# A change to a kernel

A Trainium2 kernel in raw Bass. Each change is traced through the code before it is run; then its result is given, and at the end why.

## The inputs

From the reference program:

~~~python
D_MODEL = 1024
BATCH = 1
SEQ = 128
DEPTH = 2
DEC_BATCH = 1
DEC_SEQ = 256
PAST_LEN = 128
GRID_W = 64
N_EVEN = (DEPTH + 1) // 2
N_ODD = DEPTH // 2
NA_HEADS = 8
NA_HD = 64
NA_W = NA_HEADS * NA_HD
NA_WIN_R = 8
NA_WIN_C = 16
FN_GROUPS = 4
FN_GW = 128
FN_W = FN_GROUPS * FN_GW
MIX0_IN = 3 * NA_W + FN_W
MIX0_OUT = NA_W + FN_W
HG_HEADS = 8
HG_DK = 128
HG_DV = 128
HG_KW = HG_HEADS * HG_DK
HG_VW = HG_HEADS * HG_DV
MIX1_IN = 3 * HG_KW + 2 * HG_VW
HG_CHUNK = 32
D_FF = 2816
N_SUB = 3
N_MOD = 3 * N_SUB
Q_BLOCK = 128
EPS = 1e-6
kernel_name = 'hybrid_natten_fnet_hgrn2_prefix_step'
_drawn_inputs = setup_inputs
def setup_inputs(seed: int = 0) -> dict:
    key = jax.random.key(seed)
    ks = jax.random.split(key, 20)
    nrm = lambda k, shape, s: jax.random.normal(k, shape, jnp.float32) * s
    return {
        'x_prompt': nrm(ks[0], (BATCH, SEQ, D_MODEL), 1.0),
        'x_sample': nrm(ks[1], (DEC_BATCH, DEC_SEQ, D_MODEL), 1.0),
        'cache_k': nrm(ks[2], (DEC_BATCH, N_EVEN, PAST_LEN, NA_HEADS, NA_HD), 1.0),
        'cache_v': nrm(ks[3], (DEC_BATCH, N_EVEN, PAST_LEN, NA_HEADS, NA_HD), 1.0),
        'state_hgrn': nrm(ks[4], (DEC_BATCH, N_ODD, 2, HG_HEADS, HG_DK, HG_DV), 0.5),
        'c': nrm(ks[5], (DEC_BATCH, D_MODEL), 1.0),
        'c_ctx': nrm(ks[6], (D_MODEL,), 1.0),
        'ada_w': nrm(ks[7], (DEPTH, D_MODEL, N_MOD * D_MODEL), 0.5 * D_MODEL ** -0.5),
        'ada_b': nrm(ks[8], (DEPTH, N_MOD * D_MODEL), 0.01),
        'norm_g': 1.0 + nrm(ks[9], (DEPTH, N_SUB, D_MODEL), 0.01),
        'ffn_w1': nrm(ks[10], (DEPTH, 2, D_MODEL, 2 * D_FF), D_MODEL ** -0.5),
        'ffn_w2': nrm(ks[11], (DEPTH, 2, D_FF, D_MODEL), D_FF ** -0.5),
        'mix0_w_in': nrm(ks[12], (N_EVEN, D_MODEL, MIX0_IN), D_MODEL ** -0.5),
        'mix0_w_out': nrm(ks[13], (N_EVEN, MIX0_OUT, D_MODEL), MIX0_OUT ** -0.5),
        'na_rpb': nrm(ks[14], (N_EVEN, NA_HEADS, 2 * NA_WIN_R - 1, 2 * NA_WIN_C - 1), 0.02),
        'mix1_w_in': nrm(ks[15], (N_ODD, D_MODEL, MIX1_IN), D_MODEL ** -0.5),
        'mix1_w_out': nrm(ks[16], (N_ODD, HG_VW, D_MODEL), HG_VW ** -0.5),
        'hg_lb_logits': nrm(ks[17], (DEPTH, 2, HG_KW), 1.0),
        'hg_norm_g': 1.0 + nrm(ks[18], (N_ODD, HG_DV), 0.01),
        'norm_f': 1.0 + nrm(ks[19], (D_MODEL,), 0.01),
    }
def setup_inputs(seed=0):
    import zlib
    import numpy as np
    out = dict(_drawn_inputs(seed))
    spreads = {}
    factors = {'cache_k': 3.006, 'norm_g': 5.409, 'na_rpb': 21.652, 'hg_norm_g': 54.905, 'norm_f': 31.187}
    for name, (base, spread) in spreads.items():
        noise = np.random.default_rng([zlib.crc32(name.encode()), seed]).standard_normal(out[name].shape)
        drawn = base * np.exp(spread * noise) if base else spread * noise
        out[name] = __import__('jax').numpy.asarray(drawn.astype(out[name].dtype))
    for name, factor in factors.items():
        out[name] = (out[name] * factor).astype(out[name].dtype)
    return out
~~~

## The kernel

This version passes the check below. Parts that the changes do not touch are left out, as marked.

~~~python
from contextlib import ExitStack
import numpy as np
import concourse.bass as bass
from concourse import mybir
F32 = mybir.dt.float32
F32R = mybir.dt.float32r
ALU = mybir.AluOpType
ACT = mybir.ActivationFunctionType
AX = mybir.AxisListType.X
P = 128
D = 1024
KT = D // P
# ... lines 13 to 18 stand in the diff
FT = DFF // P
HALF = FT // 2
NMOD = 9
GRID_W, ROWS = 64, 4
HEADS, HD = 8, 64
# ... lines 24 to 26 left out
SLOTS = 6
HG_HEADS = 8
# ... lines 29 to 41 left out
BW = P // COL_GROUPS
# ... lines 43 to 82 left out
STAGES = [("ffn", 0, 0), ("mix0", 0, 1), ("ffn", 0, 2), ("ffn", 1, 0), ("mix1", 1, 1), ("ffn", 1, 2)]
N_CHUNKS = {"ffn": FT + 2 * KT, "mix0": 12, "mix1": 24}
# ... lines 85 to 100 left out
BASE = [sum(N_CHUNKS[k] for k, _, _ in STAGES[:s]) for s in range(len(STAGES) + 1)]
def chunk_size(n):
    for s, (kind, _, _) in enumerate(STAGES):
        if BASE[s] <= n < BASE[s + 1]:
            return HALF * P if kind == "ffn" and n - BASE[s] >= FT else KT * 256
    return 0
def build(nc, x_prompt, x_sample, cache_k, cache_v, state_hgrn, c, c_ctx, ada_w, ada_b, norm_g,
# ... lines 108 to 110 left out
    n_stages = len(STAGES)
    total_chunks = BASE[n_stages]
    with ExitStack() as ctx:
        def sb(name, shape, dt=F32, stack=ctx):
            return stack.enter_context(nc.sbuf_tensor(name, shape, dt))
        def sem(name):
            return ctx.enter_context(nc.semaphore(name))
        ps = [ctx.enter_context(nc.psum_tensor(f"bank{i}", [P, 512], F32)) for i in range(8)]
        w_raw = [sb(f"w_raw{i}", [P, KT * 256]) for i in range(2)]
# ... lines 120 to 128 stand in the diff
        ada = [sb(f"ada{i}", [P, KT // 2, 256]) for i in range(2)]
        acc = sb("acc", [P, 2, 256])
        asum = sb("asum", [P, 4])
        cst = sb("cst", [P, C_KEEP])
        vrow = sb("vrow", [P, 2, P])
        vt = sb("vt", [P, 2 * P])
        cond = sb("cond", [P, KT, 32])
        prm = sb("prm", [P, DEPTH * NMOD * KT, 2])
        mod_a = sb("mod_a", [P, KT, 2])
        hgate = sb("hgate", [P, KT, 2])
        rr = sb("rr", [P, 2 * TB])
        warm = sb("warm", [P, 1])
        lb = sb("lb", [P, 6, 2 * HG_HEADS])
        same = sb("same", [P, IN_BLOCK, BW], mybir.dt.uint8)
        gg_base = nc.sbuf_base
        gg = sb("gg", [P, FT, 2, T], F32R)
# ... lines 145 to 147 left out
        silu_a = [sb(f"silu_a{i}", [P, T]) for i in range(2)]
        g_raw = [sb(f"g_raw{i}", [P, T]) for i in range(2)]
        rbs = sb("rbs", [P, T])
        sab = sb("sab", [P, 2, 2, 2])
# ... lines 152 to 159 left out
        vtok = at("vtok", [P, TB, NAW])
        fT = at("fT", [P, 4, T])
        bias = at("bias", [P, HEADS, SLOTS, GRID_W])
# ... lines 163 to 173 left out
        ab = xf[:, :, :].rearrange("p k t -> p (k t)").rearrange("p (b g c) -> p b g c", b=TB, g=4)
# ... lines 175 to 215 left out
        s_used = sem("w_used")
# ... lines 217 to 238 left out
        s_ms = sem("mean_ready")
        s_rs = sem("root_ready")
# ... lines 241 to 243 left out
        s_xs = sem("x_of_prompt_scaled")
        s_mod = sem("mod_ready")
        s_mh = sem("raw_hi_ready")
        s_ml = sem("raw_lo_ready")
# ... lines 248 to 253 stand in the diff
        s_sa = sem("silu_ready")
        s_gm = sem("g_ready")
        s_gh = sem("gh_ready")
        s_gl = sem("gl_ready")
# ... lines 258 to 312 left out
        RAW_ENTRY = {s: i for i, s in enumerate([s for s in range(1, n_stages) if STAGES[s][0] == "ffn"])}
# ... lines 314 to 347 left out
        def both_ways(t, h, at, lv):
            w = 1 << lv
            first = t[:, 0, h, at:at + BW]
# ... lines 351 to 369 left out
        def _(sp):
# ... lines 371 to 404 left out
            def load_mix0():
                sp.wait_ge(s_used, BASE[1])
# ... lines 407 to 409 left out
                for half in range(2):
                    for head in range(HEADS):
# ... lines 412 to 414 left out
                        sp.dma_start(bias[half * GRID_W:(half + 1) * GRID_W, head, :, :], src).then_inc(s_rpb, 16)
# ... lines 416 to 425 left out
            for s, (kind, layer, j) in enumerate(STAGES):
                n0 = BASE[s]
                if kind == "ffn":
                    w1, w2 = ffn_w1[layer, j // 2], ffn_w2[layer, j // 2]
                    first = 1 if s == 0 else 0
# ... lines 431 to 461 left out
        def _(pool):
# ... lines 463 to 475 left out
            def load_pairs(s):
                first, end = pair_at[s] + 1, min(pair_at[s] + n_pairs[s] + 1, n_all)
# ... lines 478 to 500 left out
            def block_products(pair):
# ... lines 502 to 506 left out
                for lv in range(LEVELS):
                    for d in range(2):
                        t = block_total(pair, d, lv).rearrange("p (n two) -> p n two", two=2)
                        ins = nc.gpsimd.tensor_tensor(block_total(pair, d, lv + 1), t[:, :, 0], t[:, :, 1], ALU.mult)
                    ins.then_inc(s_tot, 1)
                    pool.wait_ge(s_tot, LEVELS * pair + lv + 1)
            for s in range(2, n_stages):
                if STAGES[s][0] == "ffn":
# ... lines 515 to 524 left out
        def _(act):
            def split_hi(n, half_n, slot, size):
                act.wait_ge(s_raw[slot], 32 * half_n + 32)
                nc.scalar.activation(w_hi[slot][:, 0:size], w_raw[slot][:, 0:size], ACT.Copy).then_inc(s_hi, 1)
# ... lines 529 to 533 left out
            nc.scalar.activation(lb[:, 1:3, :], lb[:, 1:3, :], ACT.Exp).then_inc(s_lbe, 1)
            def squares(m, a, b):
                for k in range(a, b):
                    if m and k == KT - 1:
                        act.wait_ge(s_xg, m)
                        nc.scalar.activation(xf[:, k, 0:NP_], x[:, k, 0:NP_], ACT.Square)
                        act.wait_ge(s_x, 8 * m + k + 1)
                        nc.scalar.activation(xf[:, k, NP_:T], x[:, k, NP_:T], ACT.Square).then_inc(s_sq, 1)
# ... lines 542 to 548 stand in the diff
                    act.wait_ge(s_mod, m + 2)
                    nc.scalar.activation(xh[:, :, T:TX], prm[:, prm_tile(m, 0):prm_tile(m, 0) + KT, :], ACT.Copy)
                act.wait_ge(s_x, 8 * m + k + 1)
                for cnd, a, b in GROUPS:
                    last = nc.scalar.activation(xh[:, k, a:b], x[:, k, a:b], ACT.Copy, scale=mod_a[:, k, cnd:cnd + 1])
                last.then_inc(s_mh, 1)
            def raw_tiles(m, a, b):
                for k in range(a, b):
                    squares(m, k, k + 1)
                    if m in RAW_ENTRY:
                        raw_hi(m, k)
            def shifted(m, k):
                for cnd, a, b in GROUPS:
                    last = nc.scalar.activation(xh[:, k, a:b], xf[:, k, a:b], ACT.Identity,
# ... lines 563 to 575 stand in the diff
                if m in RAW_ENTRY:
                    raw_norm(m)
                    return
                if m == 0:
                    squares(0, 0, KT - 1)
                squares(m, KT - 1, KT)
                act.wait_ge(s_ms, m + 1)
                nc.scalar.activation(rr[:, :], ps[6][:, 0:2 * TB], ACT.Sqrt, bias=lb[:, 5, 0:1]).then_inc(s_rs, 1)
                if m == n_stages:
                    return
                if m:
                    act.wait_ge(s_used, BASE[m])
                    n = BASE[m] + 1
                    split_hi(n, n // 2, n % 2, chunk_size(n))
                for k in range(KT):
                    if m == 0 and k % 4 == 0:
                        if k:
                            split_hi(0, 0, 0, chunk_size(0))
                        act.wait_ge(s_ada, 4 + k)
                    for cnd, a, b in GROUPS:
# ... lines 596 to 599 left out
                        last = nc.scalar.activation(xh[:, k, a:b], xf[:, k, a:b], ACT.Identity,
                                                    bias=prm[:, prm_tile(m, 0) + k, cnd:cnd + 1])
                    last.then_inc(s_xh, 1)
                if m == 0:
                    split_hi(1, 0, 1, chunk_size(1))
            def ffn(s):
                n0, g0 = BASE[s], gh0[s]
                def w1_tile(cc, slot, cbase, size):
                    n = n0 + cc
                    act.wait_ge(s_used, n + 1)
                    nc.scalar.activation(silu_a[slot][:, :], ps[2 * slot][:, 0:T], ACT.Silu).then_inc(s_sa, 1)
                    split_hi(n + 2, n0 // 2 + cbase + 1, slot, size)
                    act.wait_ge(s_gm, g0 + cc + 1)
                    nc.scalar.activation(gg[:, bass.ds(cc, 1), 0, :].rearrange("p a t -> p (a t)"),
                                         g_raw[slot][:, :], ACT.Copy).then_inc(s_gh, 1)
# ... lines 615 to 620 stand in the diff
                                                        bias=sab[:, slot, 0, cnd:cnd + 1])
                        last.then_inc(s_sa, 1)
                    def next_weights(slot):
                        act.wait_ge(s_used, n0 + slot + 1)
                        split_hi(n0 + slot + 2, n0 // 2 + 1, slot, KT * 256)
                    def gated_hi(slot):
                        act.wait_ge(s_gm, g0 + slot + 1)
                        nc.scalar.activation(gg[:, slot, 0, :], g_raw[slot][:, :], ACT.Copy).then_inc(s_gh, 1)
                    def normed_hi(k):
                        act.wait_ge(s_xr, 8 * m + k + 1)
                        if k < KT - 1:
                            act.wait_ge(s_xrd, (KT - 1) * RAW_ENTRY[s] + k + 1)
                        else:
                            act.wait_ge(s_used, n0 + 2)
                        shifted(m, k)
                    next_weights(0)
                    raw_silu(0)
# ... lines 638 to 650 stand in the diff
                with act.Fori(1 if s in RAW_ENTRY else 0, FT // 2 - 1) as i:
                    for slot in range(2):
                        w1_tile(2 * i + slot, slot, i, KT * 256)
                for slot in range(2):
                    w1_tile(FT - 2 + slot, slot, FT // 2 - 1, HALF * P)
                def w2_next(d):
                    for half in range(2):
                        n = n0 + FT + 2 * d + half
                        act.wait_ge(s_used, n + 1)
                        split_hi(n + 2, (n0 + FT) // 2 + d + 1, half, HALF * P)
                if s + 1 in RAW_ENTRY:
                    for d in range(KT - 1):
                        w2_next(d)
                        if d:
                            raw_tiles(s + 1, d - 1, d)
                    raw_tiles(s + 1, KT - 2, KT - 1)
                    act.wait_ge(s_used, BASE[s + 1] - 1)
                    next_hi(BASE[s + 1] - 2)
# ... lines 669 to 671 left out
                if s == n_stages - 1:
                    for k in range(KT - 1):
                        squares(s + 1, k, k + 1)
                        nc.scalar.activation(z[:, k, :], x[:, k, :], ACT.Copy,
                                             scale=vt[:, V_NF + k:V_NF + k + 1]).then_inc(s_z, 1)
                    return
                squares(s + 1, 0, KT - 1)
                act.wait_ge(s_used, BASE[s + 1] - 1)
                next_hi(BASE[s + 1] - 2)
            def next_hi(n):
                if n + 1 not in BASE:
                    split_hi(n + 2, n // 2 + 1, n % 2, chunk_size(n + 2))
            def mix0(s):
                n0 = BASE[s]
                def copy_chunk(i):
                    act.wait_ge(s_used, n0 + i + 1)
                    b0, b1 = ps[2 * (i % 2)], ps[2 * (i % 2) + 1]
                    part, half = MIX0_ORDER[i]
                    if part == 2:
                        nc.scalar.activation(vtok[:, 0:2, half * 256:half * 256 + 256],
                                             b0[:, :].rearrange("p (b n) -> p b n", b=2), ACT.Copy)
                        last = nc.scalar.activation(vtok[:, 2, half * 256:half * 256 + 256], b1[:, 0:256], ACT.Copy)
# ... lines 694 to 699 left out
                    else:
                        dst = (None, kT, None, fT)[part]
                        nc.scalar.activation(dst[:, 2 * half, :], b0[:, 0:T], ACT.Copy)
                        last = nc.scalar.activation(dst[:, 2 * half + 1, :], b1[:, 0:T], ACT.Copy)
                    last.then_inc(s_pj, 1)
                def unit(t):
                    if 0 < t <= 24:
# ... lines 707 to 711 left out
                        nc.scalar.activation(probT[u % 2][:, 0:width], turned[:, 0:width], ACT.Copy).then_inc(s_pt, 1)
                    if t < 24:
# ... lines 714 to 717 left out
                        nc.scalar.activation(prob[t % 3][:, 0:width], scored[:, 0:width], ACT.Exp,
                                             bias=smax[:, t:t + 1], accum_out=ssum[:, t:t + 1]).then_inc(s_exp, 1)
                    if t >= 7 and t % 6 == 1:
                        pair = t // 6 - 1
                        act.wait_ge(s_pv, 6 * pair + 6)
                        nc.scalar.activation(gg[:, pair, 0, :], summed[:, 0:T], ACT.Copy).then_inc(s_ath, 1)
                def fourier_hi(g):
                    act.wait_ge(s_fo, 6 + g + 1)
                    nc.scalar.activation(gg[:, 4 + g, 0, :], ps[(6 + g) % 4][:, 0:T], ACT.Copy).then_inc(s_foh, 1)
# ... lines 727 to 740 left out
                fourier_hi(3)
                for t in range(21, 26):
                    unit(t)
                act.wait_ge(s_pj, pj0[s] + 8)
# ... lines 745 to 750 stand in the diff
                    raw_tiles(s + 1, 2 * i, 2 * i + 2)
                act.wait_ge(s_cache_out, 32)
                raw_tiles(s + 1, KT - 2, KT - 1)
            def mix1(s):
                n0 = BASE[s]
                def copy_chunk(i):
# ... lines 757 to 760 left out
                    act.wait_ge(s_used, n + 1)
                    if part == 4 and pair:
                        act.wait_ge(s_yg, 2 * pair)
                    if part == 3:
                        nc.scalar.activation(hv[b][:, 0:2, :], bank[0][:, :].rearrange("p (b n) -> p b n", b=2), ACT.Copy)
                        last = nc.scalar.activation(hv[b][:, 2, :], bank[1][:, 0:256], ACT.Copy)
                    else:
                        for h2 in range(2):
                            z = bank[h2][:, 0:T]
                            if part == 0:
                                last = nc.scalar.activation(hq[b][:, h2, :], z, ACT.Copy)
# ... lines 772 to 782 left out
                def decays(i):
                    pair, part = HG_ORDER[i]
                    b = pair % 2
                    if part in (1, 2):
                        d = part - 1
                        act.wait_ge(s_pj, pj0[s] + i + 1)
                        for h2 in range(2):
                            cc = d * HG_HEADS + 2 * pair + h2
                            f, k = hp_[b][:, d, h2, :], hk[b][:, d, h2, :]
                            nc.scalar.activation(f, f, ACT.Identity, bias=lb[:, 3, cc:cc + 1], scale=lb[:, 4, cc:cc + 1])
                            last = nc.scalar.activation(k, k, ACT.Copy, scale=lb[:, 4, cc:cc + 1])
# ... lines 794 to 808 left out
                def far_blocks(pair):
                    if pair:
                        act.wait_ge(s_ud, 2 * pair)
                    for h in range(2):
                        g = fill_no[pair, "far", h]
                        act.wait_ge(s_gb, g + 1)
                        nc.scalar.activation(amat[:, h, :], fill_bank(g)[:, 0:T], ACT.Copy).then_inc(s_ga, 1)
# ... lines 816 to 822 left out
                def turned(pair):
                    for h in range(2):
# ... lines 825 to 828 left out
                        nc.scalar.activation(ktok[h][:, :, :].rearrange("p a k -> p (a k)"), fill_bank(g)[:, :],
                                             ACT.Copy).then_inc(s_ga, 1)
                def summed(pair):
                    for h in range(2):
                        g = fill_no[pair, "values", h]
                        act.wait_ge(s_gb, g + 1)
                        nc.scalar.activation(sfin[h][:, :, :],
                                             fill_bank(g)[:, :].rearrange("p (d e v) -> p d e v", d=2, e=2)[:, :, 0, :],
                                             ACT.Copy).then_inc(s_ga, 1)
# ... lines 838 to 844 left out
                def rooted(pair):
                    for h in range(2):
                        g = fill_no[pair, "mean", h]
                        act.wait_ge(s_gb, g + 1)
                        nc.scalar.activation(orr[h][:, :], fill_bank(g)[:, 0:T], ACT.Sqrt,
                                             bias=lb[:, 5, 0:1]).then_inc(s_ga, 1)
                def y_hi(pair):
                    for h in range(2):
                        head = 2 * pair + h
                        act.wait_ge(s_yg, head + 1)
                        nc.scalar.activation(yh[:, head, :], yn[:, head, :], ACT.Copy).then_inc(s_oh, 1)
# ... lines 856 to 889 left out
                for slot in s_sfo:
                    act.wait_ge(slot, 32 * 4)
                for i in range(3):
                    act.wait_ge(s_used, n0 + 20 + i + 1)
# ... lines 894 to 899 stand in the diff
                {"ffn": ffn, "mix0": mix0, "mix1": mix1}[kind](s)
            norm(n_stages)
            act.wait_ge(s_ri, n_stages + 1)
            for f, (half, tb) in enumerate(PIECES):
                if f not in BY_VECTOR:
                    act.wait_ge(s_yT, half + 1)
                    nc.scalar.activation(y_piece(f), y_bank(f)[:, :], ACT.Copy,
                                         scale=rr[:, 2 * tb:2 * tb + 1]).then_inc(s_ya, 1)
        @block.vector
        def _(dve):
# ... lines 910 to 914 left out
            def split_lo(n, slot, size):
                dve.wait_ge(s_hi, n + 1)
                nc.vector.tensor_tensor(w_lo[slot][:, 0:size], w_raw[slot][:, 0:size],
                                        w_hi[slot][:, 0:size].bitcast(F32), ALU.subtract).then_inc(s_lo, 1)
# ... lines 919 to 922 left out
            def ada_half(p, half, s, first=False):
                at = p - PAIRS_FIRST - rows_before[s]
                if half == 0 and not first:
                    dve.wait_ge(s_adaT, at)
                dve.wait_ge(s_adaw[half], 16 * (p - PAIRS_FIRST) + 16)
                for k in range(KT // 2):
# ... lines 929 to 931 left out
                    for cnd in range(2):
                        scalar = cond[:, at_k, cnd:cnd + 1]
                        if at_k == 0:
                            ins = nc.vector.tensor_scalar(acc[:, cnd, :], ada[half][:, k, :], scalar, None, ALU.mult)
                        else:
                            ins = nc.vector.scalar_tensor_tensor(acc[:, cnd, :], ada[half][:, k, :], scalar,
                                                                 acc[:, cnd, :], ALU.mult, ALU.add)
# ... lines 939 to 967 left out
            nc.vector.tensor_tensor(lb[:, 2, :], lg[:, 1, :], lb[:, 0, :], ALU.subtract).then_inc(s_mod, 1)
# ... lines 969 to 987 left out
            def sum_squares(m, a=1, b=KT - 1):
                for k in range(a, b):
                    dve.wait_ge(s_sq, 8 * m + k + 1)
                    ins = nc.vector.tensor_tensor(xf[:, 0, :], xf[:, 0, :], xf[:, k, :], ALU.add)
                    if k < KT - 2:
                        link(ins)
                    else:
                        ins.then_inc(s_sqs, 1)
            def modulation(m, a, b):
                sc = prm_tile(m, 1)
                ng = vt[:, norm_col[m] + a:norm_col[m] + b].unsqueeze(2).broadcast_to([P, b - a, 2])
                return nc.vector.scalar_tensor_tensor(mod_a[:, a:b, :], prm[:, sc + a:sc + b, :], 1.0, ng,
                                                      ALU.add, ALU.mult)
# ... lines 1001 to 1004 left out
            def raw_lo(m, k):
                if k == 0:
                    dve.wait_ge(s_mh, 8 * RAW_ENTRY[m] + 1)
                    nc.vector.tensor_tensor(xl[:, :, T:TX], prm[:, prm_tile(m, 0):prm_tile(m, 0) + KT, :],
                                            xh[:, :, T:TX].bitcast(F32), ALU.subtract)
                dve.wait_ge(s_mh, 8 * RAW_ENTRY[m] + k + 1)
                for cnd, a, b in GROUPS:
                    last = nc.vector.scalar_tensor_tensor(xl[:, k, a:b], x[:, k, a:b], mod_a[:, k, cnd:cnd + 1],
                                                          xh[:, k, a:b].bitcast(F32), ALU.mult, ALU.subtract)
                last.then_inc(s_ml, 1)
            def raw_tiles(m, a, b):
                if m in RAW_ENTRY:
                    for k in range(a, b):
                        raw_lo(m, k)
            def scaled(m, k, root):
                for cnd, a, b in GROUPS:
                    last = nc.vector.scalar_tensor_tensor(xf[:, k, a:b], x[:, k, a:b], mod_a[:, k, cnd:cnd + 1],
                                                          root[:, a:b], ALU.mult, ALU.mult)
                    if k == 0 and a == 0:
                        last.then_inc(s_xs, 1)
                last.then_inc(s_xr, 1)
            def low(m, k):
                dve.wait_ge(s_xh, 8 * m + k + 1)
                for cnd, a, b in GROUPS:
                    last = nc.vector.scalar_tensor_tensor(xl[:, k, a:b], xf[:, k, a:b],
                                                          prm[:, prm_tile(m, 0) + k, cnd:cnd + 1],
# ... lines 1031 to 1041 stand in the diff
                    raw_norm(m)
                    return
                if m == n_stages:
                    dve.wait_ge(s_x, 8 * m + KT)
                    nc.vector.tensor_scalar(z[:, KT - 1, :], x[:, KT - 1, :], vt[:, V_NF + KT - 1:V_NF + KT], None,
                                            ALU.mult).then_inc(s_zv, 1)
                if m == 0:
                    first_copy(2)
                    sum_squares(0)
# ... lines 1051 to 1053 left out
                dve.wait_ge(s_rs, m + 1)
                if 0 < m < n_stages:
                    dve.wait_ge(s_mod, m + 2)
                nc.vector.reciprocal(rr[:, :], rr[:, :]).then_inc(s_ri, 1)
                if m == n_stages:
                    return
                if m == 0:
                    first_copy(0)
                    dve.wait_ge(s_rb, 1)
                    for k in range(4):
                        scaled(m, k, rb)
# ... lines 1065 to 1070 left out
                    for k in range(4, KT):
                        scaled(m, k, rb)
                    split_lo(0, 0, chunk_size(0))
                    first_copy(1)
                    for k in range(4):
                        low(m, k)
                    first_bias(1)
                    dve.wait_ge(s_ada, 8)
                    for k in range(4, KT):
                        low(m, k)
                    split_lo(1, 1, chunk_size(1))
# ... lines 1082 to 1088 left out
                for k in range(KT):
                    if k + 2 < KT:
                        scaled(m, k + 2, rb)
                    low(m, k)
                n = BASE[m] + 1
                split_lo(n, n % 2, chunk_size(n))
            def gates(s):
                dve.wait_ge(s_ada, norm_pairs[s] + 4)
                g = prm_tile(s, 2)
                link(nc.vector.tensor_scalar(hgate[:, :, :], prm[:, g:g + KT, :],
                                             0.5 if STAGES[s][0] == "ffn" else 1.0, None, ALU.mult))
            def residual(k, bank):
                for cnd, a, b in GROUPS:
                    last = nc.vector.scalar_tensor_tensor(
                        x[:, bass.ds(k, 1), a:b].rearrange("p a t -> p (a t)"), bank[:, a:b],
                        hgate[:, bass.ds(k, 1), cnd], x[:, bass.ds(k, 1), a:b].rearrange("p a t -> p (a t)"),
                        ALU.mult, ALU.add)
# ... lines 1106 to 1108 left out
            def ffn(s):
                n0, g0 = BASE[s], gh0[s]
                pa = pair_at[s]
                n_w1 = w1_pairs[s]
                late = int(s in RAW_ENTRY)
                def w1_tile(cc, slot, size, p, last=0):
                    n = n0 + cc
                    split_lo(n + 2, slot, size)
                    dve.wait_ge(s_sa, g0 + cc + 1)
                    nc.vector.tensor_tensor(g_raw[slot][:, :], silu_a[slot][:, :], ps[2 * slot + 1][:, 0:T],
                                            ALU.mult).then_inc(s_gm, 1)
# ... lines 1120 to 1127 left out
                    nc.vector.tensor_tensor(gg[:, bass.ds(cc, 1), 1, :].rearrange("p a t -> p (a t)"),
                                            g_raw[slot][:, :],
                                            gg[:, bass.ds(cc, 1), 0, :].rearrange("p a t -> p (a t)").bitcast(F32),
                                            ALU.subtract).then_inc(s_gl, 1)
                    if size != KT * 256:
                        ada_part()
                def entry():
                    def raw_scale(slot):
# ... lines 1136 to 1144 stand in the diff
                            last = nc.vector.scalar_tensor_tensor(g_raw[slot][:, a:b], g_raw[slot][:, a:b],
                                                                  sab[:, slot, 1, cnd:cnd + 1], silu_a[slot][:, a:b],
                                                                  ALU.add, ALU.mult)
                        last.then_inc(s_gm, 1)
                    def gated_lo(slot):
# ... lines 1150 to 1177 stand in the diff
                    entry()
                for slot in range(2):
                    w1_tile(2 * late + slot, slot, KT * 256, pa, None)
                with dve.Fori(1 + late, min(n_w1 + late, FT // 2 - 1)) as i:
                    for slot in range(2):
                        w1_tile(2 * i + slot, slot, KT * 256, pa + i - late, s)
                if n_w1 + late < FT // 2 - 1:
                    ada_sum(n_all - 1, s)
                    with dve.Fori(n_w1 + late, FT // 2 - 1) as i:
                        for slot in range(2):
                            w1_tile(2 * i + slot, slot, KT * 256, None)
                for slot in range(2):
                    w1_tile(FT - 2 + slot, slot, HALF * P, pa + n_w1 - 1 if n_w1 + late == FT // 2 else None, s)
                gates(s)
                if s + 1 in RAW_ENTRY:
                    scales(s + 1)
                def w2_tile(d, e, p):
                    n = n0 + FT + 2 * d
                    split_lo(n + 2, 0, HALF * P)
                    split_lo(n + 3, 1, HALF * P)
                    dve.wait_ge(s_used, n + 2)
# ... lines 1199 to 1205 left out
                if s + 1 in RAW_ENTRY:
                    for d in range(KT - 1):
                        w2_tile(d, d % 2, pa + n_w1 + d // 2 if looped and d < KT - 2 else None)
                        if d:
                            raw_tiles(s + 1, d - 1, d)
                        if d > 1:
                            sum_squares(s + 1, d - 1, d)
                    if looped:
                        ada_sum(pa + n_pairs[s] - 1, s)
                    raw_tiles(s + 1, KT - 2, KT - 1)
                    sum_squares(s + 1, KT - 2, KT - 1)
                    split_lo(BASE[s + 1], 0, chunk_size(BASE[s + 1]))
                    dve.wait_ge(s_used, BASE[s + 1])
# ... lines 1219 to 1227 left out
                sum_squares(s + 1)
                if chunk_size(BASE[s + 1]):
                    split_lo(BASE[s + 1], 0, chunk_size(BASE[s + 1]))
                dve.wait_ge(s_used, BASE[s + 1])
                residual(KT - 1, ps[5])
            def next_lo(n):
                if n + 1 not in BASE:
                    split_lo(n + 2, n % 2, chunk_size(n + 2))
            def last_residuals(s, n, bank, summed=1):
# ... lines 1237 to 1246 stand in the diff
                    if t < 24:
                        width = NP_ if units[t][2] == 0 else T
                        dve.wait_ge(s_sc, t + 1)
                        link(nc.vector.reduce_max(smax[:, t:t + 1], scored[:, 0:width], AX))
                        nc.vector.tensor_scalar(smax[:, t:t + 1], smax[:, t:t + 1], -1.0, None, ALU.mult).then_inc(s_mx, 1)
                        dve.wait_ge(s_exp, t + 1)
                        link(nc.vector.reciprocal(srec[:, t:t + 1], ssum[:, t:t + 1]))
                        nc.vector.tensor_scalar(prob[t % 3][:, 0:width], prob[t % 3][:, 0:width],
                                                srec[:, t:t + 1], None, ALU.mult).then_inc(s_pn, 1)
# ... lines 1256 to 1312 left out
                for i in range(3):
                    dve.wait_ge(s_used, n0 + 8 + i + 1)
                    for e in range(2):
                        residual(2 * i + e, ps[2 * (1 - i % 2) + e])
                    copy_rows(s, 11 + i)
# ... lines 1318 to 1324 stand in the diff
                    b = pair % 2
                    dve.wait_ge(s_dec, 2 * pair + 2)
                    if pair:
                        dve.wait_ge(s_ud, 2 * pair)
                    nc.vector.tensor_tensor(qq[:, 1, :, :], hq[b][:, :, :], hp_[b][:, 0, :, :], ALU.mult)
                    nc.vector.tensor_tensor(qq[:, 0, :, :], hq[b][:, :, :], hp_[b][:, 1, :, :], ALU.mult).then_inc(s_un, 1)
# ... lines 1331 to 1335 left out
                def grow_keys(pair, lv):
# ... lines 1337 to 1341 left out
                    for d in range(2):
                        k = halves(hk[pair % 2][:, d, :, :], lv)[:, :, d, :]
                        last = nc.vector.tensor_tensor(k, k, totals(pair, d, lv, 1 - d), ALU.mult)
                    last.then_inc(s_kg, 1)
                def grow_queries(pair, lv):
# ... lines 1347 to 1350 left out
                    for d in range(2):
                        q = halves(qq[:, 1 - d, :, :], lv)[:, :, 1 - d, :]
                        last = nc.vector.tensor_tensor(q, q, totals(pair, d, lv, d), ALU.mult)
                    last.then_inc(s_un, 1)
                def keep_diagonal(pair):
# ... lines 1356 to 1359 left out
                    nc.vector.tensor_tensor(near[:, :, :], near_part(fill_bank(g)),
                                            cst[:, C_ID32:C_ID32 + BW].unsqueeze(1).broadcast_to([P, 2 * TB, BW]),
                                            ALU.mult).then_inc(s_ge, 1)
                def keep_level(pair, lv):
# ... lines 1364 to 1366 left out
                    nc.vector.copy_predicated(near[:, :, :], same[:, lv, :].unsqueeze(1).broadcast_to([P, 2 * TB, BW]),
# ... lines 1368 to 1389 left out
                def gate_y(pair):
                    dve.wait_ge(s_pj, pj0[s] + HG_AT[pair, 4] + 1)
                    dve.wait_ge(s_yo, 2 * pair + 2)
                    for h in range(2):
                        y = yn[:, 2 * pair + h, :]
                        nc.vector.tensor_tensor(y, y, sg[:, h, :], ALU.mult).then_inc(s_yg, 1)
                def finish_last(h):
# ... lines 1397 to 1402 left out
                    nc.vector.tensor_tensor(yn[:, head, :], yn[:, head, :], sg[:, h, :], ALU.mult).then_inc(s_yg, 1)
# ... lines 1404 to 1457 left out
                for i in range(3):
                    next_lo(n0 + 20 + i)
                    dve.wait_ge(s_used, n0 + 20 + i + 1)
# ... lines 1461 to 1472 left out
            for f in BY_VECTOR:
                half, tb = PIECES[f]
                dve.wait_ge(s_yT, half + 1)
                nc.vector.tensor_scalar(y_piece(f), y_bank(f)[:, :], rr[:, 2 * tb:2 * tb + 1], None,
                                        ALU.mult).then_inc(s_yv, 1)
        @block.tensor
        def _(pe):
            def mm3(out, a, b, first, last):
                (ah, al), (bh, bl) = a, b
                nc.tensor.matmul(out, ah, bh, start=first, stop=False)
                nc.tensor.matmul(out, ah, bl, start=False, stop=False)
                return nc.tensor.matmul(out, al, bh, start=False, stop=last)
# ... lines 1485 to 1549 left out
            def mean_part(m, k):
# ... lines 1551 to 1554 left out
                for tb in range(TB):
# ... lines 1556 to 1558 left out
                if k:
                    last.then_inc(s_ms, 1)
            def y_turn(k):
# ... lines 1562 to 1568 left out
                for tb in range(TB):
# ... lines 1570 to 1573 left out
            def norm(m):
# ... lines 1575 to 1578 left out
                if 0 < m < n_stages and STAGES[m][0] != "ffn":
# ... lines 1580 to 1582 left out
            def spread(m):
                pe.wait_ge(s_ri, m + 1)
                for tb in range(TB):
                    last = nc.tensor.matmul(rb[:, tb * P:(tb + 1) * P], rr[:, 2 * tb:2 * tb + 1].broadcast_to([P, P]),
                                            ident, start=True, stop=True)
                last.then_inc(s_rb, 1)
# ... lines 1589 to 1599 stand in the diff
                    if STAGES[m - 1][0] != "ffn":
                        pe.wait_ge(s_x, 8 * m + 6 + 2 * slot)
                    pe.wait_ge(s_lo, BASE[m] + slot + 1)
                    for k in range(KT):
# ... lines 1604 to 1610 stand in the diff
                        elif k < KT - 1:
                            last.then_inc(s_xrd, 1)
                    last.then_inc(s_used, 1)
            def first_products(m, ws):
                n = BASE[m]
                outs = [ps[e][:, 0:T] for e in range(4)]
                def low(k):
                    pe.wait_ge(s_xl, 8 * m + k + 1)
                    for e in range(2):
                        last = nc.tensor.matmul(outs[e], ws[0][2 * k + e][0], xl[:, k, 0:T], start=False, stop=(k == KT - 1))
                    return last
                pe.wait_ge(s_lo, n + 1)
                for k in range(KT):
                    if m == 0 and k == 2:
                        first_turn(1)
                    if m == 0 and k == 4:
                        for kk in range(4):
                            low(kk)
                    pe.wait_ge(s_xh, 8 * m + k + 1)
                    for e in range(2):
                        for w in ws[0][2 * k + e]:
                            nc.tensor.matmul(outs[e], w, xh[:, k, 0:T], start=(k == 0 and w is ws[0][e][0]), stop=False)
                    if m:
                        if k == 0:
                            pe.wait_ge(s_hi, n + 2)
                        for e in range(2):
                            nc.tensor.matmul(outs[2 + e], ws[1][2 * k + e][0], xh[:, k, 0:T], start=(k == 0), stop=False)
                for k in range(4 if m == 0 else 0, KT):
                    last = low(k)
                last.then_inc(s_used, 1)
                pe.wait_ge(s_lo, n + 2)
                for k in range(KT):
                    for e in range(2):
                        if m == 0:
                            nc.tensor.matmul(outs[2 + e], ws[1][2 * k + e][0], xh[:, k, 0:T], start=(k == 0), stop=False)
                        nc.tensor.matmul(outs[2 + e], ws[1][2 * k + e][1], xh[:, k, 0:T], start=False, stop=False)
                        last = nc.tensor.matmul(outs[2 + e], ws[1][2 * k + e][0], xl[:, k, 0:T], start=False, stop=(k == KT - 1))
                last.then_inc(s_used, 1)
# ... lines 1649 to 1651 left out
            def features(m, n, slot, between=None):
                pe.wait_ge(s_lo, n + 1)
                outs = [ps[2 * slot + e][:, 0:T] for e in range(2)]
                ws = [wtile(slot, k, 256, e * P, (e + 1) * P) for k in range(KT) for e in range(2)]
# ... lines 1656 to 1660 left out
                last.then_inc(s_used, 1)
            def tokens(n, slot, between=None):
# ... lines 1663 to 1671 left out
                last.then_inc(s_used, 1)
            def last_products(s, n, parts, bank, between=None):
                pe.wait_ge(s_lo, n + 4)
                pe.wait_ge(s_x, 8 * (s + 1) + 4)
                for e in range(2):
# ... lines 1677 to 1680 left out
                    last.then_inc(s_used if e else s_half, 1)
            def out_products(i, parts, k0, k1, between=None):
# ... lines 1683 to 1689 left out
                if k1 == KT:
                    last.then_inc(s_used, 1)
            def ffn(s):
# ... lines 1693 to 1695 left out
                late = int(s in RAW_ENTRY)
# ... lines 1697 to 1699 left out
                def w1_tile(cc, slot, turn=None, entered=None):
# ... lines 1701 to 1703 left out
                    ws = w1_weights(slot)
# ... lines 1705 to 1711 left out
                    last.then_inc(s_used, 1)
# ... lines 1713 to 1727 left out
                def w2_tile(d, bank, guard, turn=None, between=None):
                    if guard:
                        pe.wait_ge(s_x, 8 * (s + 1) + d - 1)
                    for half in range(2):
# ... lines 1732 to 1740 left out
                        last.then_inc(s_used, 1)
# ... lines 1742 to 1759 left out
            def mix0(s):
# ... lines 1761 to 1838 left out
                def out_step(i, k, first=False, last=False):
# ... lines 1840 to 1842 left out
                    if last:
                        ins.then_inc(s_used, 1)
# ... lines 1845 to 2106 left out
~~~

## The check

Each version is built for the chip and then run in the instruction-level simulator with its race detector on. The run must end, and the outputs must be finite and agree with the reference within bounds. A version can fail by a data race, a semaphore race, a deadlock, NaN or inf, wrong values, a read of memory that it has not written, or a refusal by the build. The simulator fills memory that was never written with NaN and refuses most reads of bytes that still belong to an earlier tile. The race detector takes semaphore waits and drains, with what follows from them, as order. Queue order serves between TensorE's matmuls and transposes, except in the row-tile case below; on another engine it does not order a compute instruction's write after an earlier compute instruction's read, whatever the distance. It also counts as data races, when nothing orders them, two engines on one PSUM bank and 32-partition quadrant, reads included; two matmuls from different row tiles of one tiling mode into one bank and quadrant; and two Pool instructions in which different Q7 cores both read or both write the same 16 partitions, the cores being counted from each operand's start partition. A wait on an engine's compute instruction covers its earlier compute instructions. Most reads of SBUF or PSUM bytes last written under another tensor's name are refused, padding included.

## Change 1, to the kernel above

~~~diff
--- before.py
+++ after.py
@@ -13,6 +13,7 @@
 NP_, NS_ = 128, 256
 T = NP_ + NS_
 TX = T + 2
+XP = T + 16
 TB = T // P
 DEPTH = 2
 DFF = 2816
@@ -120,9 +121,9 @@
         w_hi = [sb(f"w_hi{i}", [P, KT * 256], F32R) for i in range(2)]
         w_lo = [sb(f"w_lo{i}", [P, KT * 256], F32R) for i in range(2)]
         x = sb("x", [P, KT, T])
-        xh = sb("xh", [P, KT, TX], F32R)
+        xh = sb("xh", [P, KT, XP], F32R)
         xl_base = nc.sbuf_base
-        xl = sb("xl", [P, KT, TX], F32R)
+        xl = sb("xl", [P, KT, XP], F32R)
         xin = nc.alloc_sbuf_tensor_at("xin", [P, TB, D], F32, offset=xl_base)
         z = nc.alloc_sbuf_tensor_at("z", [P, KT, T], F32, offset=xl_base)
         xf = sb("xf", [P, KT, T])
@@ -248,6 +249,7 @@
         s_xrd = sem("raw_read")
         s_rbs = sem("root_copied")
         s_ar = sem("raw_products_scaled")
+        s_sab = sem("shift_products_copied")
         s_xr = sem("x_scaled")
         s_xh = sem("xh_ready")
         s_xl = sem("xl_ready")
@@ -542,7 +544,7 @@
                         continue
                     act.wait_ge(s_x, 8 * m + k + 1)
                     nc.scalar.activation(xf[:, k, :], x[:, k, :], ACT.Square).then_inc(s_sq, 1)
-                    if k == KT - 2:
+                    if k == KT - 2 and not (m in RAW_ENTRY and STAGES[m - 1][0] != "ffn"):
                         nc.scalar.activation(warm[:, 0:1], lb[:, 5, 0:1], ACT.Sqrt)
             def raw_hi(m, k):
                 if k == 0:
@@ -563,13 +565,13 @@
                                                 bias=prm[:, prm_tile(m, 0) + k, cnd:cnd + 1])
                 last.then_inc(s_xh, 1)
             def raw_norm(m):
-                squares(m, KT - 1, KT)
-                raw_hi(m, KT - 1)
-                act.wait_ge(s_ms, m + 1)
-                nc.scalar.activation(rr[:, :], ps[6][:, 0:2 * TB], ACT.Sqrt, bias=lb[:, 5, 0:1]).then_inc(s_rs, 1)
                 act.wait_ge(s_used, BASE[m])
                 n = BASE[m] + 1
                 split_hi(n, n // 2, n % 2, chunk_size(n))
+                squares(m, KT - 1, KT)
+                act.wait_ge(s_ms, m + 1)
+                nc.scalar.activation(rr[:, :], ps[6][:, 0:2 * TB], ACT.Sqrt, bias=lb[:, 5, 0:1]).then_inc(s_rs, 1)
+                raw_hi(m, KT - 1)
                 act.wait_ge(s_rb, m + 1)
                 nc.scalar.activation(rbs[:, :], rb[:, 0:T], ACT.Copy).then_inc(s_rbs, 1)
             def norm(m):
@@ -615,6 +617,10 @@
                 def entry():
                     m, first = s, 2 * RAW_ENTRY[s]
                     def raw_silu(slot):
+                        act.wait_ge(s_used, n0 + slot + 1)
+                        for e in range(2):
+                            nc.scalar.activation(sab[:, slot, e, :], ps[2 * slot + e][:, T:TX], ACT.Copy).then_inc(s_sab, 1)
+                        act.wait_ge(s_sab, 2 * (first + slot) + 2)
                         act.wait_ge(s_ar, first + slot + 1)
                         for cnd, a, b in GROUPS:
                             last = nc.scalar.activation(silu_a[slot][:, a:b], silu_a[slot][:, a:b], ACT.Silu,
@@ -638,13 +644,10 @@
                     for k in range(3):
                         normed_hi(k)
                     gated_hi(0)
-                    normed_hi(3)
-                    normed_hi(4)
+                    for k in range(3, KT):
+                        normed_hi(k)
                     next_weights(1)
-                    normed_hi(5)
                     raw_silu(1)
-                    normed_hi(6)
-                    normed_hi(7)
                     gated_hi(1)
                 if s in RAW_ENTRY:
                     entry()
@@ -745,6 +748,7 @@
                 act.dma_start(new_v[0, 0].rearrange("t h d -> t (h d)"), vtok[:, 0, :]).then_inc(s_cache_out, 16)
                 act.wait_ge(s_nk, 1)
                 act.dma_start(new_k[0, 0].rearrange("t h d -> t (h d)"), nk[:, :]).then_inc(s_cache_out, 16)
+                nc.scalar.activation(warm[:, 0:1], lb[:, 5, 0:1], ACT.Sqrt)
                 for i in range(3):
                     act.wait_ge(s_used, n0 + 8 + i + 1)
                     next_hi(n0 + 8 + i)
@@ -894,6 +898,7 @@
                     next_hi(n0 + 20 + i)
                     if i == 1:
                         raw_tiles(s + 1, 0, 4)
+                nc.scalar.activation(warm[:, 0:1], lb[:, 5, 0:1], ACT.Sqrt)
                 raw_tiles(s + 1, 4, KT - 1)
             for s, (kind, _, _) in enumerate(STAGES):
                 norm(s)
@@ -1031,11 +1036,11 @@
                                                           xh[:, k, a:b].bitcast(F32), ALU.add, ALU.subtract)
                 last.then_inc(s_xl, 1)
             def raw_norm(m):
-                raw_lo(m, KT - 1)
+                n = BASE[m] + 1
+                split_lo(n, n % 2, chunk_size(n))
                 dve.wait_ge(s_rs, m + 1)
                 nc.vector.reciprocal(rr[:, :], rr[:, :]).then_inc(s_ri, 1)
-                n = BASE[m] + 1
-                split_lo(n, n % 2, chunk_size(n))
+                raw_lo(m, KT - 1)
                 dve.wait_ge(s_rbs, RAW_ENTRY[m] + 1)
             def norm(m):
                 if m in RAW_ENTRY:
@@ -1136,9 +1141,7 @@
                         dve.wait_ge(s_used, n0 + slot + 1)
                         a, b = ps[2 * slot], ps[2 * slot + 1]
                         nc.vector.tensor_tensor(silu_a[slot][:, :], a[:, 0:T], rbs[:, :], ALU.mult)
-                        nc.vector.tensor_copy(sab[:, slot, 0, :], a[:, T:TX])
-                        nc.vector.tensor_tensor(g_raw[slot][:, :], b[:, 0:T], rbs[:, :], ALU.mult)
-                        nc.vector.tensor_copy(sab[:, slot, 1, :], b[:, T:TX]).then_inc(s_ar, 1)
+                        nc.vector.tensor_tensor(g_raw[slot][:, :], b[:, 0:T], rbs[:, :], ALU.mult).then_inc(s_ar, 1)
                     def raw_gate(slot):
                         dve.wait_ge(s_sa, g0 + slot + 1)
                         for cnd, a, b in GROUPS:
@@ -1150,28 +1153,25 @@
                         dve.wait_ge(s_gh, g0 + slot + 1)
                         nc.vector.tensor_tensor(gg[:, slot, 1, :], g_raw[slot][:, :], gg[:, slot, 0, :].bitcast(F32),
                                                 ALU.subtract).then_inc(s_gl, 1)
-                    scaled(s, 0, rbs)
-                    scaled(s, 1, rbs)
+                    for k in range(3):
+                        scaled(s, k, rbs)
                     raw_scale(0)
+                    scaled(s, 3, rbs)
+                    scaled(s, 4, rbs)
                     split_lo(n0 + 2, 0, KT * 256)
-                    scaled(s, 2, rbs)
-                    scaled(s, 3, rbs)
                     raw_gate(0)
                     low(s, 0)
+                    scaled(s, 5, rbs)
                     low(s, 1)
-                    scaled(s, 4, rbs)
                     low(s, 2)
-                    scaled(s, 5, rbs)
+                    scaled(s, 6, rbs)
+                    low(s, 3)
                     gated_lo(0)
-                    low(s, 3)
-                    scaled(s, 6, rbs)
-                    low(s, 4)
                     scaled(s, 7, rbs)
-                    low(s, 5)
+                    for k in range(4, KT):
+                        low(s, k)
                     raw_scale(1)
                     split_lo(n0 + 3, 1, KT * 256)
-                    low(s, 6)
-                    low(s, 7)
                     raw_gate(1)
                     gated_lo(1)
                 if late:
@@ -1237,10 +1237,10 @@
                 sum_squares(s + 1, summed, KT - 2)
                 dve.wait_ge(s_half, mixer_no[s] + 1)
                 residual(KT - 2, ps[bank])
-                raw_tiles(s + 1, KT - 2, KT - 1)
                 sum_squares(s + 1, KT - 2, KT - 1)
                 dve.wait_ge(s_used, n + 4)
                 residual(KT - 1, ps[bank + 1])
+                raw_tiles(s + 1, KT - 2, KT - 1)
             def mix0(s):
                 n0 = BASE[s]
                 def unit(t):
@@ -1318,7 +1318,8 @@
                     next_lo(n0 + 8 + i)
                     add_rows(s, 11 + i)
                     raw_tiles(s + 1, 2 * i, 2 * i + 2)
-                last_residuals(s, n0 + 8, 4)
+                    sum_squares(s + 1, max(1, 2 * i), 2 * i + 2)
+                last_residuals(s, n0 + 8, 4, 6)
             def mix1(s):
                 n0 = BASE[s]
                 def start_pair(pair):
@@ -1589,11 +1590,12 @@
             def raw_products(m, ws):
                 first = 8 * RAW_ENTRY[m]
                 def of_norm(k):
-                    if k == 1:
+                    late = STAGES[m - 1][0] != "ffn"
+                    if k == (3 if late else 1):
                         mean_part(m, 0)
-                    if k == 2:
+                    if k == (4 if late else 2):
                         mean_part(m, KT - 1)
-                    if k == 5:
+                    if k == (6 if late else 4):
                         spread(m)
                 pe.wait_ge(s_ada, pair_at[m])
                 for slot in range(2):
@@ -1604,7 +1606,7 @@
                         if slot == 0:
                             pe.wait_ge(s_ml, first + k + 1)
                         for e in range(2):
-                            last = mm3(ps[2 * slot + e][:, 0:TX], ws[slot][2 * k + e], (xh[:, k, :], xl[:, k, :]),
+                            last = mm3(ps[2 * slot + e][:, 0:TX], ws[slot][2 * k + e], (xh[:, k, 0:TX], xl[:, k, 0:TX]),
                                        k == 0, k == KT - 1)
                         if slot == 0:
                             of_norm(k)
~~~

### Trace

1. Hunks in order.
- `XP = T + 16` is added, value 400.
- `xh` and `xl` grow from [P, 8, 386] to [P, 8, 400]; `xin` and `z` still alias at `xl_base`.
- `s_sab` is a new semaphore.
- ACT `squares`: the warm Sqrt is skipped for a raw entry after a mixer.
- ACT `raw_norm`: the weight split moves first, and `raw_hi(m, 7)` moves behind the Sqrt of `ps[6]`.
- ACT `raw_silu`: two copies `ps[2*slot+e][:, T:TX]` to `sab`, increments and a wait on `s_sab`.
- ACT `entry`: normed_hi 3..7 come before `next_weights(1)`.
- ACT mix0 and mix1: one warm Sqrt each.
- DVE `raw_norm`: the split comes first, `raw_lo(7)` after the reciprocal.
- DVE `raw_scale`: loses both `sab` copies; `s_ar` moves to the `g_raw` product.
- DVE `entry`: scaled, low and split are reordered.
- DVE `last_residuals`: raw tile 6 moves after residual 7.
- DVE mix0: `sum_squares` pieces in the loop, and `summed=6`.
- PE `of_norm`: mean and spread fire at 3, 4, 6 after mixers, and 1, 2, 4 otherwise.
- PE `mm3`: operands are sliced to `0:TX`.

2. Do the wider tiles break anything? Growth is 2 × 8 × 14 × 4 = 896 bytes per partition, small. `xl` now takes 12800 bytes and the aliases `xin` and `z` take 12288 each, so both still fit. Columns 386..399 are never written; would any printed operand read them? The only whole-row use printed was in `mm3`, now cut to `0:TX`, while the other uses are `0:T`, `a:b` or `T:TX`. Left-out lines cannot be judged, but nothing printed reads the padding.

3. Could the new `raw_norm` order deadlock after a mixer? Take m=2, with RAW_ENTRY 0. ACT waits `s_used` BASE[2], splits chunk BASE[2]+1, squares tile 7 after `s_x` 24, then waits `s_ms` 3. PE in slot 0 needs `s_ml` 1..7 for k=0..6. `raw_lo(6)` stands at the end of `last_residuals` and needs `s_mh` 7, which ACT gives in `raw_tiles(s+1, 6, 7)` before `norm`. PE reaches `mean_part(m, KT - 1)` at k=4, needing squares and `s_sqs`, both already issued. ACT then does Sqrt, DVE the reciprocal, ACT `raw_hi(7)`, DVE `raw_lo(7)`. PE spreads at k=6, waiting only for `s_ri`, then does k=7. After an FFN, m=3, spread at k=4 likewise precedes the need for tile 7. No cycle.

4. Does DVE still see its own residual 7 before `raw_lo(7)` reads `x[:, 7]`? `raw_lo` waits `s_mh` 8·RAW_ENTRY+8; that increment follows `act.wait_ge(s_x, 8 * m + k + 1)` in `raw_hi`. Ordered. For tile 6 the same chain runs through `s_x` 8m+7.

5. mix0 sums: i=0 gives range(1,2), i=1 gives 2,3, i=2 gives 4,5. Then `sum_squares(s + 1, 6, 6)` is empty, and 6..7 adds tile 6 and increments `s_sqs` once. Tiles 1..6 are each added once. The waits `s_sq` 8m+k+1 are met by ACT's `raw_tiles` in the same trip, which depends on residuals that DVE issued earlier. No double count and no cycle.

6. Entry, by hand for s=2. DVE: scaled 0,1,2; raw_scale 0; scaled 3,4; split; raw_gate 0; low 0; scaled 5; low 1, 2; scaled 6; low 3; gated_lo 0; scaled 7; low 4..7; raw_scale 1. ACT: split, raw_silu 0, normed 0,1,2, gated_hi 0, normed 3..7, split, raw_silu 1, gated_hi 1. `raw_gate(0)` needs `s_sa` from ACT's first silu, which needs `s_ar` 1 from raw_scale 0. `low(3)` needs normed_hi 3, whose `s_xr` came with scaled 3. scaled 7 comes before low 7, and normed_hi 7 needs `s_used` n0+2, given by PE's slot 1 after `s_lo` BASE+2 from `raw_norm`. The chain advances to the end, so no deadlock.

7. `s_sab` counts: each entry slot adds 2. With first=0, slot 0 waits 2 and slot 1 waits 4; for m=3, first=2, the waits are 6 and 8. Only ACT increments it, in the same queue, so the threshold is exact. The later DVE reader of `sab[:, slot, 1, ...]` waits `s_sa`, issued after the copies. The SBUF side of `sab` closes there.

8. What of the PSUM side of those copies? ACT after the change: `act.wait_ge(s_used, n0 + slot + 1)`, then for e=0 and 1 an ACT read of `ps[2 * slot + e][:, T:TX]`. DVE: `dve.wait_ge(s_used, n0 + slot + 1)`, then `tensor_tensor(silu_a..., a[:, 0:T], rbs...)` with a = `ps[2*slot]`, and the same with b = `ps[2*slot+1]`. Each bank is 512 fp32 columns, so columns 0..383 and 384..385 share a bank, across all 128 partitions and so all four quadrants. The Trainium skill's PSUM page says ScalarE and VectorE accesses to one bank and quadrant collide, reads against reads included, even at disjoint columns, and that the guard must be by bank and quadrant.

9. Is there some other edge between the two? For slot 0, the ACT copies need `s_used` n0+1 and, through `next_weights(0)`, the raw weight load. `act.wait_ge(s_ar, first + slot + 1)` stands after the copies, so it does not hold them behind `raw_scale(0)`. On the DVE side, the waits before `raw_scale(0)` are `s_rbs` (an ACT copy before `entry`) and `s_used`; no wait on `s_sab` or on the new split's `s_hi` precedes the product, since `split_lo(n0 + 2, ...)` comes later. Neither direction is ordered.

10. Slot 1: DVE passes `low(7)`, so `s_xh` 8 is behind it, but that is ACT work before `next_weights(1)`. DVE then reads `ps[2]` and `ps[3]` while ACT splits weights and copies from the same banks; again `s_ar` is waited only afterwards. The same pair is unordered. The FFN's ordinary `w1_tile` differs: ACT reads `ps[2 * slot]` and DVE `ps[2 * slot + 1]`, separate banks.

11. The remaining places. The warm Sqrt reads `lb` and writes the scratch `warm`, with no reader printed. `scaled` overwrites `xf` after `s_rbs`, which follows `s_rb`, PE's spread and the earlier mean reads. `normed_hi(k)` overwrites `xh[:, k]` after `s_xrd` or `s_used` n0+2. These hold.

12. Weighing: the arithmetic, counts and progress hold, so no hang or wrong sum is expected first. The unordered ScalarE and VectorE reads of banks 0 to 3 appear at the first raw entry (stage 2) on every schedule, since no semaphore path separates them. The forecast is a data race of the PSUM bank kind.

Verdict before the run: it fails with a data race (chance of passing: 4 in 100).

### Result

The version failed with a data race.

~~~text
PsumBankConflict: PSUM bank conflict (core 0): Activation READ(bank0) and the earlier DVE READ(bank0) both use PSUM bank 0, partitions 0-31, and nothing orders them: the earlier instruction is DVE instruction #667 and engine Activation is only synchronized with DVE instructions through #660.
Prior Instruction I-3388 : DVE TensorTensor wait:S[w_used]>=51 out=[dt.float32@silu_a0_set:[[384, 128], [1, 384]]] in=[dt.float32@bank0_set:[[512, 128], [1, 384]], dt.float32@rbs_set:[[384, 128], [1, 384]]] op=AluOpType.mult 
Current Instruction I-1344 : ACT Activation wait:S[w_used]>=51 out=[dt.float32@sab_set:[[8, 128], [1, 2]]] in=[dt.float32@bank0_set+384:[[512, 128], [1, 2]], 0, 1, 0] func=ActivationFunctionType.Copy  update:S[shift_products_copied]++1
~~~

## Trying a fix

Steps 8 and 9 found it: Activation's `sab` copy I-1344 and DVE product #667 both wait `w_used` 51 and read bank0; Activation knows DVE only through #660. Step 10 is slot 1. `raw_scale` must wait for both `s_sab` increments, so `s_ar` covers all bank reads again.

~~~diff
--- before.py
+++ after.py
@@ -1140,4 +1140,5 @@
                     def raw_scale(slot):
                         dve.wait_ge(s_used, n0 + slot + 1)
+                        dve.wait_ge(s_sab, 4 * RAW_ENTRY[s] + 2 * slot + 2)
                         a, b = ps[2 * slot], ps[2 * slot + 1]
                         nc.vector.tensor_tensor(silu_a[slot][:, :], a[:, 0:T], rbs[:, :], ALU.mult)
~~~

Each slot adds two, so the waits are 2 and 4, then 6 and 8 at stage 3. Both copies now precede both products. ACT's copies need no DVE work placed behind `raw_scale`: slot 1 needs only scaled 7 and `raw_gate(0)`, issued before. A hidden second fault in the left-out PE or padding uses remains the main risk; a deadlock is unlikely. Chance of passing: 86 in 100.

The patched version passed the check.

The run confirms that both slots pass with the `s_sab` wait; the patched version was not run on a chip. The wait cures the fault at every raw entry and gives up any overlap of the copies with that slot's products. In the forecast, "slot 1 needs only scaled 7 and `raw_gate(0)`" is false: `s_used` n0+2 also needs `raw_lo` of tile 7, the reciprocal and `split_lo` of chunk BASE+1. All are issued before `raw_scale(1)`.

## Why change 1 failed

The deciding rule, in the message and in the Trainium skill's PSUM page, is one engine at a time per bank and quadrant, reads included. Before the change both `sab` copies shared VectorE's queue with the products, and ScalarE waited for `s_ar`. A chip can be harmed where the reads overlap in time: the page reports the collision error for this pair at disjoint columns, with mostly wrong data.

The trace in hindsight. Steps 8 and 9 decided it: one bank, two engines, and the `s_ar` wait behind the copies.

Step 10 is false where it says "so `s_xh` 8 is behind it": `low` waits for `8 * m + k + 1`, which is 24 for tile 7 at m=2. The conclusion for slot 1 follows from the code. The failing run stopped at slot 0, and the patched version orders both slots, so no run shows that pair unordered.

The other recounted numbers hold: 12800 and 12288 bytes, the `s_sab` waits 2, 4, 6 and 8, and the sums over tiles 1 to 6. The patched version keeps the wider tiles, the reordered norm and entry, and the new sums, so the doubts about deadlock and padding in steps 2 to 6 are settled for the simulator, though no run tested those hunks alone. The padding step leaned partly on left-out lines.

To carry over. When a PSUM read moves to another engine, check that a wait orders it against the old engine's remaining accesses to that bank and quadrant, even at other columns; a shared wait on the producing matmul does not order the two readers.
